# A change to a kernel

A Trainium2 kernel in Tile. Each change is traced through the code before it is run; then its result is given, and at the end why.

## The inputs

From the reference program:

~~~python
D_MODEL = 1024
BATCH = 1
SEQ = 256
DEPTH = 2
GRID_W = 64
CTX_LEN = 256
D_MIX = D_MODEL
F_GROUPS = 4
F_GROUP_DIM = 64
F_WIDTH = F_GROUPS * F_GROUP_DIM
MLA_HEADS = 8
QK_NOPE_DIM = 64
QK_ROPE_DIM = 32
V_HEAD_DIM = 64
MLA_WIDTH = MLA_HEADS * V_HEAD_DIM
Q_LORA_RANK = 256
KV_LORA_RANK = 128
CONV_WIDTH = D_MIX - F_WIDTH - MLA_WIDTH
CONV_KERNEL = 31
D_IN = F_WIDTH + Q_LORA_RANK + KV_LORA_RANK + QK_ROPE_DIM + 2 * CONV_WIDTH
SPLITS = (F_WIDTH,
          F_WIDTH + Q_LORA_RANK,
          F_WIDTH + Q_LORA_RANK + KV_LORA_RANK,
          F_WIDTH + Q_LORA_RANK + KV_LORA_RANK + QK_ROPE_DIM)
D_FF = 4 * D_MODEL
N_MOD = 6
ROPE_BASE = 10000.0
ROPE_AXIS_DIM = QK_ROPE_DIM // 2
ATTN_SCALE = (QK_NOPE_DIM + QK_ROPE_DIM) ** -0.5
Q_BLOCK = 128
EPS = 1e-6
DEPTH_2 = 1
N_BRANCH = 3
MIX_W = D_MODEL // 2
RWKV_HEAD = 64
RWKV_HEADS = MIX_W // RWKV_HEAD
RWKV_DECAY_RANK = 64
RWKV_A_RANK = 64
RWKV_G_RANK = 128
RWKV_GN_EPS = RWKV_HEAD * 1e-5
S5_GROUP = 16
def setup_inputs(seed=0):
    out = dict(first_inputs(seed))
    for name, value in second_inputs(seed + 1).items():
        if name != "x":
            out[name + "_2"] = value
    return out
def setup_inputs(seed=0):
    import zlib
    import numpy as np
    out = dict(_drawn_inputs(seed))
    spreads = {}
    factors = {'norm1_g': 3.886,
     'q_norm_g': 8.0,
     'kv_norm_g': 8.0,
     'b_dw': 8.0,
     'conv_ln_g': 4.95,
     'conv_ln_b': 8.0,
     'norm_mix_2': 3.165,
     'rw_w_up_2': 2.75,
     'rw_a0_2': 5.663,
     'rw_k_k_2': 64.0,
     'rw_k_a_2': 7.025,
     'rw_ln_w_2': 37.313,
     'rw_ln_b_2': 41.993,
     's5_a_re_2': 64.0,
     's5_a_im_2': 38.024,
     's5_b_re_2': 52.368,
     's5_b_im_2': 54.104,
     's5_c_re_2': 54.04,
     's5_c_im_2': 52.2,
     's5_log_step_2': 42.744,
     's5_b_glu_2': 64.0,
     'gla_norm_2': 7.646,
     'norm_mem_2': 8.0,
     'norm_xattn_2': 8.0,
     'norm_ffn_2': 17.091,
     'ffn_conv_b_2': 17.455,
     'norm_final_2': 7.968}
    for name, (base, spread) in spreads.items():
        noise = np.random.default_rng([zlib.crc32(name.encode()), seed]).standard_normal(out[name].shape)
        drawn = base * np.exp(spread * noise) if base else spread * noise
        out[name] = __import__('jax').numpy.asarray(drawn.astype(out[name].dtype))
    for name, factor in factors.items():
        out[name] = (out[name] * factor).astype(out[name].dtype)
    return out
~~~

## The kernel

This version passes the check below. Parts that the changes do not touch are left out, as marked.

~~~python
from contextlib import ExitStack, contextmanager
from types import SimpleNamespace
import numpy as np
import concourse.bacc as bacc
import concourse.bass as bass
import concourse.tile as tile
from concourse import mybir
from concourse.bass_utils import run_bass_kernel_spmd
F32 = mybir.dt.float32
F32R = mybir.dt.float32r
U32 = mybir.dt.uint32
AF = mybir.ActivationFunctionType
ALU = mybir.AluOpType
AX = mybir.AxisListType
PSUM = bass.MemoryType.PSUM
P = 128
T = 256
# ... lines 18 to 54 left out
    row = (n // 64).astype(np.float32)
# ... lines 56 to 86 left out
        at = 0
# ... lines 88 to 115 left out
    off, at = {}, 0
# ... lines 117 to 200 left out
        self.core, self.key, self.engine = core, key, engine
# ... lines 202 to 209 left out
        self.core, self.pool, self.bufs, self.slots = core, pool, bufs, {}
    def tile(self, shape, dt, tag=None, bufs=None, **kw):
        if tag is not None:
            kw.update(tag=tag, bufs=bufs or self.bufs)
        t = self.pool.tile(shape, dt, **kw)
        if tag is not None:
            used = self.core.used
            slots = self.slots.setdefault(tag, [])
            if len(slots) == kw["bufs"]:
                old = min(slots, key=lambda n: used.get(n, 0.0))
                slots.remove(old)
                used[t.name] = used.get(old, 0.0)
            slots.append(t.name)
        return t
# ... lines 224 to 231 left out
        self.columns = {}
# ... lines 233 to 241 left out
        row = ap.ap[0][0] or 1
# ... lines 243 to 290 left out
        at = max(self.clock[key], ready)
# ... lines 292 to 300 left out
        for ap, write in ops:
# ... lines 302 to 314 left out
        for ap, write in ops:
# ... lines 316 to 345 left out
    def sums(self, ones="ones"):
        g = self.g
        ps = g.psum("ax")
# ... lines 349 to 351 left out
class Early:
# ... lines 353 to 367 left out
    def shifts(self, blocks, pss):
# ... lines 369 to 371 left out
        V = g.nc.vector
# ... lines 373 to 377 left out
        sh = g.sm.tile([P, KD, 2, 2], F32R, tag="sh", bufs=1, name=g.nm("sh"))
        g.split(self.shift.rearrange("p i k -> p k i"), sh[:, :, 0], sh[:, :, 1])
        ps = g.psum("ax")
        for i, b in enumerate(blocks):
            for k, (wh, wl) in enumerate(b):
                g.nc.tensor.matmul(ps[:, 4 * i:4 * i + 4], wh, sh[:, k].rearrange("p q i -> p (q i)"), start=k == 0, stop=False,
                                   skip_group_check=True)
                g.nc.tensor.matmul(ps[:, 4 * i:4 * i + 2], wl, sh[:, k, 0], start=False, stop=k == KD - 1,
                                   skip_group_check=True)
# ... lines 387 to 398 left out
class Prog:
# ... lines 400 to 405 left out
        self.cp = pool
# ... lines 407 to 420 left out
    def c(self, name):
        p, o, n = C_OFF[name]
        return self.cst[p][:, o:o + n]
    def later(self, tile, after):
        self.nc.vector.tensor_copy(tile[:, 0:1], after[:, 0:1])
    def load_cst(self, part, pool, after=None):
# ... lines 427 to 450 left out
        if self.dump_to is not None and name in self.dump_to:
            self.nc.sync.dma_start(self.a[name], ap)
    def psum(self, tag="mm"):
        return self.ps.tile([P, 512], F32, tag=tag, bufs=self.nbanks[tag], name=self.nm(tag))
# ... lines 455 to 474 left out
        per = 1024 // wide
        per = per // kt * kt if kt <= per else (kt + 1) // 2 if wide == P else per
# ... lines 477 to 501 left out
        mm = self.nc.tensor.matmul
        mm(out, lh, rh, start=start, stop=False, **kw)
        mm(out, lh, rl, start=False, stop=False, **kw)
        mm(out, ll, rh, start=False, stop=stop, **kw)
# ... lines 506 to 509 left out
        at = 0
# ... lines 511 to 561 left out
        for _ in self.stream(jobs):
            pass
    def warm(self, after=None):
        t = self.sm.tile([P, 1], F32, tag="warm", bufs=1, name=self.nm("warm"))
        self.nc.scalar.activation(t, self.eps(4) if after is None else after, AF.Abs_reciprocal_sqrt, bias=self.eps(4))
# ... lines 567 to 603 left out
        for at in range(24):
# ... lines 605 to 629 left out
        for _ in range(n):
# ... lines 631 to 637 left out
    def scale1(self, mod, at, k=slice(None)):
# ... lines 639 to 646 left out
    def norm_mod(self, sq, mod, shift, streams, out, slot, early=None):
# ... lines 648 to 654 left out
        for k in range(KD):
            hi, lo = slot()
            t = self.tmp(n)
            if late:
                self.scale1(mod, shift + 1, slice(k, k + 1))
            for i in streams:
                s = slice(i * T, i * T + T)
                sh = mod[:, i, 8 * shift + k:8 * shift + k + 1]
                self.stt(t[:, s], self.x[k][:, s], s1[:, i, k:k + 1], r[:, s])
                nc.scalar.activation(hi[:, s], t[:, s], AF.Identity, bias=sh)
                self.stt(lo[:, s], t[:, s], sh, hi[:, s].bitcast(F32), ALU.add, ALU.subtract)
            out.append((hi, lo))
            yield
    def resid(self, mod, gate, streams, sq=None, early=None):
        def evac(m, ps):
            for i in streams:
                s = slice(i * T, i * T + T)
# ... lines 672 to 689 left out
    def memory(self):
# ... lines 691 to 693 left out
        ms = [self.tmp(T, "mem") for _ in range(KD)]
# ... lines 695 to 708 left out
        def keep(dst, ps):
            t = self.tmp(ps.shape[1], "kv")
            nc.scalar.copy(t, ps)
            nc.sync.dma_start(dst, t)
        def values():
            ps = [None]
            for ci in range(8):
                def load(ci=ci):
                    return self.wsplit(a["wv"][ci], 4, 1024, T)
                def run(wb, ci=ci):
                    if ci % 2 == 0:
                        ps[0] = self.psum("ax")
                    for k in range(4):
                        hi, lo = mn[4 * (ci % 2) + k]
                        for tau in range(2):
                            s = slice(tau * P, tau * P + P)
                            self.mm3(ps[0][:, tau * T:tau * T + T], hi[:, s], lo[:, s], *wb(k, 0), ci % 2 == k == tau == 0,
                                     ci % 2 == 1 and k == 3, skip_group_check=True)
# ... lines 727 to 730 left out
        def jobs():
            self.mark("mem.k")
            yield from self.jobs(a["wk"], KD, P, mn, T, lambda m, ps: keep(self.kd[:, m], ps[:, :T]), tag="ax")
# ... lines 734 to 749 left out
    def transposed(self, p, n):
        pt = self.psum("ax")
        for o in range(0, n, P):
            self.nc.tensor.transpose(pt[:, o:o + P], p[:, o:o + P], self.c("ident"))
# ... lines 754 to 761 left out
    def layer(self, l, sq):
        with self.banks(f"m{l}", mm=2, sc=2, ax=3), self.pool(f"tm{l}") as tp:
# ... lines 764 to 767 left out
        with ExitStack() as es:
            es.enter_context(self.banks(f"f{l}", mm=5, ax=2))
# ... lines 770 to 777 left out
    def mixer(self, l, sq):
# ... lines 779 to 786 left out
        names = ("u0", "u1", "ckv", "cq", "zf", "kv", "q")
# ... lines 788 to 803 left out
        def ev_in(m, ps):
# ... lines 805 to 813 left out
            elif k == "ckv":
                nc.scalar.copy(ckv, ps)
# ... lines 816 to 819 left out
            elif k[0] == "c":
                nc.scalar.copy(cq[j][:, :n], ps[:, :n])
                E["cq"].done = j == 1
            else:
                nc.scalar.copy(zf[j][:, :n], ps[:, :n])
# ... lines 825 to 833 left out
        def values_keys():
# ... lines 835 to 846 left out
            for tt in range(4):
                ps = self.psum()
                s = slice(tt * P, tt * P + P)
                self.mm3(ps, ckvn[0][:, s], ckvn[1][:, s], *wv, True, True)
                v = self.tmp(512, "v")
                nc.scalar.copy(v, ps)
# ... lines 853 to 870 left out
        def small(name, rhs, at):
            w = self.tm.tp.tile([P, 512], F32, tag=name, name=self.nm(name), bufs=1)
            self.later(w, zf[1])
            nc.sync.dma_start(w, a[f"{name}{l}"][0])
            yield
            for m in range(2):
                ps = self.psum("ax")
# ... lines 878 to 883 left out
        def fourier():
# ... lines 885 to 890 left out
            for tt in range(n // P):
                ps = self.psum("ax")
# ... lines 893 to 896 left out
                nc.scalar.copy(t, ps)
                ab.append(t)
                yield []
            for j in range(2):
                ps = self.psum("ax")
# ... lines 902 to 910 left out
                nc.scalar.copy(yf[j][:, :n], ps[:, :n])
                yield
            yield from end
        def conv():
# ... lines 915 to 930 left out
            ps = self.psum("ax")
# ... lines 932 to 947 left out
        def proj(pr):
            if pr % 2 == 0:
                pair_w["q"] = self.wsplit(a[f"w_uq{l}"][pr // 2], 2, 1024)
            wq = pair_w["q"]
            for e in range(2):
                hd = 2 * pr + e
# ... lines 954 to 961 left out
            self.mm3(ps, *wkv[0](0, pr), ckvn[0], ckvn[1], True, True)
            for e in range(2):
                kt_ = kts[2 * (pr % 2) + e]
                self.split(ps[64 * e:64 * e + 64, :], kt_[0:64, 0, :], kt_[0:64, 1, :])
        units = [(pr, si, qt, e) for pr in range(4) for si in streams for qt in range(2) for e in range(2)]
        per = len(units) // 4
        st = [{} for _ in units]
        def scores(t):
            pr, si, qt, e = units[t]
            if t % per == per - 3 and pr < 3:
                proj(pr + 1)
            q, kk = qs[2 * pr + e], kts[2 * (pr % 2) + e]
            k0 = 0 if si == 0 else 2
            nk = (4 - k0) * P
            f = slice(si * T + qt * P, si * T + qt * P + P)
# ... lines 977 to 982 left out
        def turn(t):
# ... lines 984 to 986 left out
            nc.scalar.copy(st[t]["pt"][:, :nk], pts[:, :nk])
        def values(t):
            pr, si, qt, e = units[t]
            if e == 0:
                return
            if t % per == 1:
                po[pr] = self.psum()
            k0, nk, f = (st[t][q] for q in ("k0", "nk", "f"))
            for kt in range(nk // P):
                for e in range(2):
                    hd = 2 * pr + e
                    nc.tensor.matmul(po[pr][64 * e:64 * e + 64, f], vt[k0 + kt][:, hd * 64:hd * 64 + 64],
                                     st[t - 1 + e]["pt"][:, kt * P:kt * P + P], start=kt == 0,
                                     stop=kt == nk // P - 1, tile_position=(0, 64 * e))
            if t % per == per - 1:
                cat[2 + pr] = slot()
                self.split(po[pr][:, :n], *cat[2 + pr])
        def attention():
# ... lines 1005 to 1007 left out
            for _ in range(4):
# ... lines 1009 to 1044 left out
        if l:
            for _ in filler.gen:
                pass
        for k in range(8):
            self.dump(f"cat{l}_{k}", cat[k][0].bitcast(F32))
# ... lines 1050 to 1063 left out
    def mlp(self, l, sq):
# ... lines 1065 to 1095 left out
        for _ in self.norm_mod(sq, mod, 3, streams, h, slot, self.early):
            next(first)
        self.mark(f"L{l}.mlp")
        for _ in first:
# ... lines 1100 to 1107 left out
        for qd in range(4):
            if qd < 3:
                for _ in up(qd + 1):
# ... lines 1111 to 1118 left out
        for k in range(8):
            self.dump(f"xl{l}_{k}", self.x[k])
        return sq
    def block1(self):
# ... lines 1123 to 1126 left out
        with ExitStack() as es:
# ... lines 1128 to 1136 left out
            cc = self.v("cc").rearrange("p (k i) -> p k i", i=2)
            self.cs = self.c1.tile([P, KD, 32], F32, name="cs")
            nc.vector.memset(self.cs, 0.0)
            nc.scalar.activation(self.cs[:, :, 0:2], cc, AF.Silu)
# ... lines 1141 to 1162 left out
        ps = sq.sums()
# ... lines 1164 to 1219 left out
    def halves(i):
        return slice(64 * (i % 2), 64 * (i % 2) + 64)
    def rwkv_in(self, h, done):
        nc = self.nc
        cp = self.rw
        mu = self.v("rw_mu")
        self.mark("rw.in")
        prs = [cp.tile([P, 2, T], F32, name=f"rw_in{q}") for q in range(7)]
        sh = [prs[i // 2][:, i % 2, :] for i in range(14)]
        def ev(m, ps):
            i = (12, 4, 5, 6, 7, 0, 1, 2, 3, 8, 9, 10, 11, 13)[m]
            t = sh[i]
# ... lines 1232 to 1235 left out
        self.rw_sh = prs, sh
        yield from self.jobs(self.a["w2_rw"], KD, P, h, T, ev, lead=2, early=self.early, lead2=1)
    def rwkv(self, out, ins):
        wa_, k_, r_, v_, all_ = ins
        yield wa_
        prs, sh = self.rw_sh
        nc = self.nc
        V = nc.vector
        mm = nc.tensor.matmul
        a = self.a
        cp = self.rw
        A3 = "p (c t) -> p c t"
        H3 = "p (h t) -> p h t"
        hp = cc_ = self.halves
        self.mark("rw.prep")
        r, k, v, wa, gd = sh[0:4], sh[4:8], sh[8:12], sh[12], sh[13]
        flat = [t.rearrange("p e t -> p (e t)") for t in prs]
        quads = [cp.tile([P, 1024], F32, name=f"rw_m{q}") for q in range(6)]
        tiles = [t[:, e * 512:e * 512 + 512] for t in quads for e in range(2)]
        half = [t[:, e * T:e * T + T] for t in tiles for e in range(2)]
        Tk = [cp.tile([P, 2, 512], F32, name=f"rw_tok{q}") for q in range(3)]
        Bt, Kt, Vt = Tk
        wup = Bt[:, 0, :]
        nc.sync.dma_start(wup, a["rw_up"])
        nc.scalar.activation(wa[0:64, :], wa[0:64, :], AF.Tanh)
        E = Kt.rearrange("p a b -> p (a b)")
        dec = cp.tile([P, 4, 4], F32, name="rw_dec")
        sig, av = half[0:4], half[4:8]
        for j in range(4):
            s = slice(j * P, j * P + P)
            pw = self.psum("ax")
            mm(pw[:, :T], wup[0:64, s], wa[0:64, :], start=True, stop=True)
            nc.scalar.activation(sig[j], pw[:, :T], AF.Sigmoid, bias=self.v("rw_w0")[:, j:j + 1])
            pq = self.psum("ax")
            mm(pq[:, :T], wup[64:128, s], wa[64:128, :], start=True, stop=True)
            nc.scalar.activation(av[j], pq[:, :T], AF.Sigmoid, bias=self.v("rw_a0")[:, j:j + 1])
            yield
        def tokens(q, src):
            for tau in range(2):
                pt = self.psum("ax")
                for j in range(4):
                    nc.tensor.transpose(pt[:, j * P:j * P + P], src[j][:, tau * P:tau * P + P], self.c("ident"))
                nc.scalar.copy(Tk[q][:, tau, :], pt)
        kkc = self.v("rw_k_k")
        yield k_
        cs, en, sq, rs = (half[8 + 4 * i:12 + 4 * i] for i in range(4))
        for j in range(4):
            V.tensor_tensor_scan(cs[j], self.c("scanm"), sig[j], 0.0, op0=ALU.mult, op1=ALU.add)
            nc.scalar.activation(sq[j], k[j], AF.Square, scale=kkc[:, j:j + 1])
        yield
        for p in range(2):
            pn = self.psum("ax")
            for j in range(2):
                mm(pn[:, j * T:j * T + T], self.c("blk"), sq[2 * p + j], start=True, stop=True)
            nc.scalar.activation(tiles[10 + p], pn, AF.Ln, bias=self.eps(1))
        yield []
        nc.scalar.activation(quads[5], quads[5], AF.Exp, scale=-0.5)
        for t in (quads[3], E):
            self.later(t, quads[5])
# ... lines 1295 to 1301 stand in the diff
            e_ = E[:, j * T:j * T + T].rearrange(A3, t=64)
            kac = self.v("rw_k_a")[:, j:j + 1]
            self.stt(rs[j], k[j], kkc[:, j:j + 1], rs[j])
            V.tensor_mul(sq[j], rs[j], av[j])
            V.tensor_scalar(av[j], av[j], kac, self.ka1[:, j:j + 1], op0=ALU.mult, op1=ALU.add)
            V.tensor_mul(av[j], k[j], av[j])
            V.tensor_mul(K[j], av[j], en[j])
            V.tensor_copy(AR[j][:, :, 0, 0], rs[j].rearrange(A3, t=64)[:, :, 0])
            V.tensor_mul(AR[j][:, :, 0, 1:64], rs[j].rearrange(A3, t=64)[:, :, 1:64], e_[:, :, 0:63])
            V.tensor_mul(AR[j][:, :, 1, :], r[j].rearrange(A3, t=64), e_)
            self.stt(av[j], r[j], self.v("rw_r_k")[:, j:j + 1], av[j])
            V.tensor_mul(B[j], sq[j], en[j])
            yield
        tokens(0, B)
        tokens(1, K)
        yield v_
        tokens(2, v)
        for p in range(2):
            pb = self.psum("ax")
            for j in range(2):
                mm(pb[:, j * T:j * T + T], self.c("blk"), av[2 * p + j], start=True, stop=True)
            V.tensor_mul(flat[4 + p], pb, flat[4 + p])
        yield all_
        nc.scalar.activation(gd, gd, AF.Sigmoid)
        yield self.ins
        yield []
        def bc(name, lo=0, n=8):
            return self.c(name)[:, lo:lo + 64].unsqueeze(1).to_broadcast([P, n, 64])
        self.mark("rw.mat")
        Ls, Ts, Us, MG = [], [], [], []
        for par in range(2):
            hr = slice(64 * par, 64 * par + 64)
            L = tiles[10 + par]
            pl = self.psum("ax")
            for tau in range(2):
                for j in range(4):
                    o = (4 * tau + j) * 64
                    for cc in range(2):
                        c = 2 * tau + cc
                        mm(pl[cc_(c), o:o + 64], AR[j][hr, c, 0, :], B[j][hr, c * 64:c * 64 + 64], start=True, stop=True)
            nc.scalar.copy(L, pl)
            yield []
            tms, u0 = tiles[par], tiles[2 + par]
            t3, u3 = tms.rearrange(H3, t=64), u0.rearrange(H3, t=64)
            V.tensor_mul(t3, L.rearrange(H3, t=64), bc("lv0n"))
            V.tensor_add(t3, t3, bc("eye64"))
            gm, hm, m_ = (t.rearrange(H3, t=64) for t in tiles[4 + 3 * par:7 + 3 * par])
            for src, lo, up in ((B, gm, None), (K, hm, m_)):
                for tau in range(2):
                    pp = self.psum("ax").rearrange("p (h e t) -> p h e t", h=4, e=2)
                    for j in range(4):
                        for cc in range(2):
                            c = 2 * tau + cc
                            mm(pp[cc_(c), j, :, :], src[j][hr, c * 64:c * 64 + 64], AR[j][hr, c, :, :],
                               start=True, stop=True)
                    qs = slice(4 * tau, 4 * tau + 4)
                    if up is None:
                        V.tensor_mul(u3[:, qs, :], pp[:, :, 0, :], bc("lv0tn", n=4))
                    else:
                        V.tensor_mul(up[:, qs, :], pp[:, :, 0, :], bc("up_s", n=4))
                    V.tensor_mul(lo[:, qs, :], pp[:, :, 1, :], bc("up_i", n=4))
                    yield []
            V.tensor_add(u3, u3, bc("eye64"))
            Ls.append(L)
            Ts.append(tms)
            Us.append(u0)
            MG.append((m_, gm, hm))
        def prod(lhs, rhs):
            p_ = self.psum("ax")
            for q in range(8):
                for cc in range(2):
                    f = slice(q * 64, q * 64 + 64)
                    mm(p_[cc_(cc), f], lhs[cc_(cc), f], rhs[cc_(cc), f], start=True, stop=True)
            return p_
        for l in range(5):
            ys = []
            for par in range(2):
                ll, y = flat[par], flat[2 + par]
                nc.gpsimd.tensor_mul(ll.rearrange(H3, t=64), Ls[par].rearrange(H3, t=64), bc("lv", 64 * l))
                py = prod(ll, Us[par])
                nc.scalar.copy(y, py)
                ys.append(y)
            yield [ys[0]]
            for par in range(2):
# ... lines 1386 to 1459 stand in the diff
            pm = self.psum("ax")
            mm(pm, self.c("blk"), Yp[p], start=True, stop=True)
            self.stt(Yp[p], pm, -1.0 / 64, Yp[p], ALU.mult, ALU.add)
            nc.scalar.activation(sq[p], Yp[p], AF.Square)
        yield
        for p in range(2):
            pm = self.psum("ax")
            mm(pm, self.c("blk"), sq[p], start=True, stop=True)
            nc.scalar.activation(rs[p], pm, AF.Ln, bias=self.eps(2), scale=1.0 / 64)
        nc.scalar.activation(quads[2], quads[2], AF.Exp, scale=-0.5)
        for p in range(2):
            V.tensor_mul(Yp[p], Yp[p], rs[p])
            for j in (2 * p, 2 * p + 1):
                V.tensor_scalar(Y[j], Y[j], self.v("rw_ln_w")[:, j:j + 1], self.v("rw_ln_b")[:, j:j + 1],
                                op0=ALU.mult, op1=ALU.add)
            V.tensor_add(Yp[p], Yp[p], flat[4 + p])
            V.tensor_mul(Yp[p], Yp[p], tiles[p])
        yield
        for j in range(4):
            self.dump(f"y_rw{j}", Y[j])
            out.append(Y[j])
    def columns2(self, after):
        nc = self.nc
        V = nc.vector
        pp = self.pre
        def t16(name, n=16):
            return pp.tile([P, n], F32, name="pre_" + name)
        self.mu1, self.ka1 = t16("mu1", 14), t16("ka1", 4)
        self.later(self.mu1, after)
        self.later(self.ka1, after)
        V.tensor_scalar(self.mu1, self.v("rw_mu"), -1.0, 1.0, op0=ALU.mult, op1=ALU.add)
        V.tensor_scalar(self.ka1, self.v("rw_k_a"), -1.0, 1.0, op0=ALU.mult, op1=ALU.add)
        ar, ai, ls = self.v("s5_a_re"), self.v("s5_a_im"), self.v("s5_ls")
        dt, mag, ang, k, h, sn, cs_ = (t16(n) for n in ("dt", "mag", "ang", "k", "h", "sn", "cs"))
        tmp = t16("tmp")
        self.later(dt, after)
# ... lines 1496 to 1501 left out
        V.tensor_scalar(k, k, magic, None, op0=ALU.subtract)
# ... lines 1503 to 1512 left out
        V.tensor_scalar(cs_, h, -2.0, 1.0, op0=ALU.mult, op1=ALU.add)
        nr, ni, den, fr, fi = dt, ang, k, t16("fr"), t16("fi")
        V.tensor_mul(nr, mag, cs_)
# ... lines 1516 to 1529 left out
        powers = [(cs_, sn)]
        for q in range(7):
            pr, pi = powers[-1]
            nr, ni = t16(f"pr{q + 1}"), t16(f"pi{q + 1}")
            V.tensor_mul(nr, pr, pr)
            V.tensor_mul(tmp, pi, pi)
            V.tensor_sub(nr, nr, tmp)
            self.stt(ni, pr, 2.0, pi)
            powers.append((nr, ni))
        pw = pp.tile([P, 4, 2, 16], F32, name="pre_pw")
        V.tensor_mul(pw[:, 0, 0], mag, cs_)
# ... lines 1541 to 1543 left out
        for at, q in ((1, 1), (3, 2)):
# ... lines 1545 to 1555 left out
    def s5_tables(self):
        nc = self.nc
        V = nc.vector
        m4, pw, powers, fr, fi = self.s5_pre
        cp = self.s5t
        tab = cp.tile([P, 2, 16, 64], F32, name="s5_tab")
# ... lines 1562 to 1566 left out
        frb, fib = (t.unsqueeze(2).to_broadcast([P, 16, 32]) for t in (fr, fi))
        cf = cp.tile([P, 2, 16, 32], F32, name="s5_cf")
# ... lines 1569 to 1579 left out
        for q, (pr, pi) in enumerate(powers):
            w = 1 << q
            prb = pr.unsqueeze(2).to_broadcast([P, 16, w])
            pib = pi.unsqueeze(2).to_broadcast([P, 16, w])
# ... lines 1584 to 1596 left out
    def s5(self, u, cp, ready):
        nc = self.nc
        V = nc.vector
        mm = nc.tensor.matmul
        m4, pw, tab, cf = self.s5_tab
        self.mark("s5.core")
        bw = cp.tile([P, 2, 4, P], F32, name="s5_b")
        bt = cp.tile([P, 2, 16, 32], F32, name="s5_bt")
# ... lines 1605 to 1610 left out
        m1, m2, m3, m_ = (scratch() for _ in range(4))
        zs = [scratch() for _ in range(4)]
        J4 = "p (j t) -> p j t"
        ins = [bw]
        for l in range(3):
            pps = []
            for e in range(2):
                pps.append(self.psum("fx"))
                wide = zs[2 * (l % 2) + e]
                nc.scalar.copy(wide.rearrange("p (j q c) -> p j q c", j=4, q=4),
                               pw[:, l, e].rearrange("p (q j) -> p j q", q=4).unsqueeze(3).to_broadcast([P, 4, 4, 32]))
                for jj in range(4):
                    mm(pps[e][:, jj * P:jj * P + P], wide[:, jj * P:jj * P + P], self.c("ident"), start=True, stop=True)
            yield
            t = cp.tile([P, 2, 4, P], F32, name=f"s5_in{l}")
# ... lines 1626 to 1636 left out
        d0 = cp.tile([P, 4, 64], F32, name="s5_d0")
        E4 = "p (j e t) -> p j e t"
        Z4 = "p (e j t) -> p e j t"
        for h in range(2):
            qs = (2 * h, 2 * h + 1)
            pj = [self.psum("fx") for _ in qs]
            for jj in range(4):
                for part in range(2):
                    for s in range(4):
                        for q, ps in zip(qs, pj):
                            r = slice(32 * q, 32 * q + 32)
                            for e in range(2):
                                hr = slice(64 * e, 64 * e + 64)
                                o = (2 * jj + part) * 64
                                mm(ps[hr, o:o + 64], ins[3 - s][r, part, jj, hr], u[jj][r, s * 64:s * 64 + 64],
                                   start=s == 0, stop=s == 3, tile_position=(32 * q, 64 * e))
                yield []
            for q, ps in zip(qs, pj):
                js = slice(4 * q, 4 * q + 4)
                co, si = (tab[:, e, js, :].unsqueeze(2).to_broadcast([P, 4, 2, 64]) for e in range(2))
# ... lines 1657 to 1663 left out
                V.tensor_mul(d0, self.c("scanm").rearrange(J4, t=64), m4[:, js].unsqueeze(2).to_broadcast([P, 4, 64]))
# ... lines 1665 to 1669 left out
                co, si = (tab[:, e, js, :].unsqueeze(1).to_broadcast([P, 2, 4, 64]) for e in range(2))
# ... lines 1671 to 1676 left out
        py = [self.psum("fx") for _ in range(2)]
        def to(q, jj, a, b):
            o = jj % 2 * T
            return py[jj // 2][32 * q:32 * q + 32, o + a:o + b]
        cl = cf
        other = cp.tile([P, 2, 16, 32], F32, name="s5_cl")
        for l in range(5):
            if l:
                ar, ai = (pw[:, 0, e].unsqueeze(2).to_broadcast([P, 16, 32]) for e in range(2))
# ... lines 1686 to 1694 left out
                for jj in range(4):
                    for part in range(2):
                        for q in range(4):
                            mm(to(q, jj, (l - 1) * 64 + 1, l * 64), cl[:, part, 4 * q + jj, :],
                               zs[q].rearrange(Z4, e=2, j=4)[:, part, jj, 0:63], start=False,
                               stop=l == 4 and part == 1, tile_position=(0, 32 * q), skip_group_check=True)
            if l < 4:
                pk = self.psum("ax")
# ... lines 1703 to 1707 left out
                kl = cp.tile([P, 4, 32], F32, tag="s5_k", bufs=2, name=self.nm("s5_k"))
                nc.scalar.copy(kl.rearrange("p j t -> p (j t)"), pk[:, :P])
                yield
                for jj in range(4):
                    for q in range(4):
                        r = slice(32 * q, 32 * q + 32)
                        mm(to(q, jj, l * 64, T), kl[r, jj, :], u[jj][r, 0:T - l * 64], start=l == jj % 2 == 0, stop=False,
                           tile_position=(32 * q, 32 * q), skip_group_check=True)
                yield []
        yield
        for jj in range(4):
            t = (m1, m2, m3, m_)[jj][:, :T]
            self.stt(t, u[jj], self.v("s5_d")[:, jj:jj + 1], py[jj // 2][:, jj % 2 * T:jj % 2 * T + T], ALU.mult, ALU.add)
            nc.scalar.activation(u[jj].rearrange("p (c s) -> p s c", s=4), t.rearrange("p (s c) -> p s c", s=4),
                                 AF.Gelu_apprx_tanh)
    def s5_glu(self, u, res):
        nc = self.nc
        ys = []
        for jj in range(4):
            hi, lo = self.hl(T, True)
            self.split(u[jj], hi, lo)
            ys.append((hi, lo))
# ... lines 1730 to 1737 left out
        return self.jobs(self.a["w2_glu"], 4, 256, ys, T, ev)
    def gla_in(self, h, cp, done):
# ... lines 1740 to 1742 left out
        gku = cp.tile([P, T], F32, name="gk_up")
        nc.sync.dma_start(gku, a["gk_up"])
        gkd = cp.tile([P, T], F32, name="gla_gkd")
        qk = [cp.tile([P, T], F32, name=f"gla_qk{m}") for m in range(4)]
        go = [cp.tile([P, T], F32, name=f"gla_go{m}") for m in range(4)]
        vt = [cp.tile([P, 512], F32, name=f"gla_v{tau}") for tau in range(2)]
        self.gla_t = gku, gkd, qk, go, vt
        gqk = [gkd] + qk
        yield from self.jobs(a["w2_gqk"], KD, P, h, T, lambda m, ps: nc.scalar.copy(gqk[m], ps[:, :T]))
        vps = []
        for ci in range(4):
            def load(ci=ci):
                return self.wsplit(a["w2_gv"][ci], 2, 1024, 512)
            def run(wb, ci=ci):
                if ci == 0:
                    vps.extend(self.psum() for _ in range(2))
                for k in range(2):
                    hi, lo = h[2 * ci + k]
                    for tau in range(2):
                        s = slice(tau * P, tau * P + P)
                        self.mm3(vps[tau], hi[:, s], lo[:, s], *wb(k, 0), ci == 0 and k == 0, ci == 3 and k == 1)
                if ci == 3:
                    for tau in range(2):
                        nc.scalar.copy(vt[tau], vps[tau])
# ... lines 1767 to 1772 left out
    def gla(self, cp, out, ins):
        yield ins
        nc = self.nc
        V = nc.vector
        mm = nc.tensor.matmul
        gku, gkd, qk, go, vt = self.gla_t
        hp = cc_ = self.halves
        self.mark("gla.prep")
        pz = self.psum("fx")
        for i in range(2):
            mm(pz[:, i * T:i * T + T], gku[0:16, i * P:i * P + P], gkd[0:16, :], start=True, stop=True)
        z, az = (cp.tile([P, 512], F32, name="gla_" + q) for q in ("z", "az"))
        for i in range(2):
            nc.scalar.activation(z[:, i * T:i * T + T], pz[:, i * T:i * T + T], AF.Identity,
# ... lines 1787 to 1791 left out
        cs = cp.tile([P, 2, 4, 64], F32, name="gla_cs")
# ... lines 1793 to 1795 left out
        eb = cp.tile([P, 2, 4, 64], F32, name="gla_eb")
# ... lines 1797 to 1801 left out
        for i in range(2):
            V.tensor_sub(e4[:, i], cs[:, i, :, 63:64].to_broadcast([P, 4, 64]), cs[:, i])
# ... lines 1804 to 1810 left out
        at = cp.tile([P, 2, 4, P], F32, name="gla_att")
# ... lines 1812 to 1814 left out
        for tau in range(2):
            for i in range(2):
                o = (2 * tau + i) * P
                nc.tensor.transpose(pt[:, o:o + P], kd[i][:, tau * P:tau * P + P], self.c("ident"))
        kt = cs.rearrange("p i c t -> p i (c t)")
        nc.scalar.copy(kt, pt.rearrange("p (a b) -> p a b", a=2))
        self.mark("gla.core")
        for par in range(2):
            hr = slice(64 * par, 64 * par + 64)
            pa = self.psum("fx")
            for c in range(4):
                for i in range(2):
                    o = ((c // 2) * 2 + i) * 64
                    s = slice(c * 64, c * 64 + 64)
                    mm(pa[cc_(c), o:o + 64], ki[i][hr, s], qd[i][hr, s], start=True, stop=True)
            for cc in range(2):
                r = slice(64 * cc, 64 * cc + 64)
                for tau in range(2):
                    V.copy_predicated(at[r, tau, par::2, r],
                                      self.c("up_i")[r].bitcast(U32).unsqueeze(1).to_broadcast([64, 2, 64]),
                                      pa[r, tau * P:tau * P + P].rearrange("p (i t) -> p i t", i=2))
            yield
        S = [None]
        for c in range(3):
            pu = self.psum("fx")
            tau = c // 2
            for hd in range(4):
                mm(pu[hp(hd), (hd // 2) * P:(hd // 2) * P + P], kt[cc_(c), tau, hd * 64:hd * 64 + 64],
                   vt[tau][cc_(c), hd * P:hd * P + P], start=True, stop=True)
            Sn = cp.tile([P, 4, P], F32, name=f"gla_S{c}")
            nc.gpsimd.memset(Sn, 0.0)
            for hd in range(4):
                r, i = hp(hd), hd // 2
                if c:
                    self.stt(Sn[r, hd], S[-1][r, hd], eb[r, i, c, 63:64], pu[r, i * P:i * P + P], ALU.mult, ALU.add)
                else:
                    V.tensor_copy(Sn[r, hd], pu[r, i * P:i * P + P])
            S.append(Sn)
            yield []
        for hd in range(4):
            yield
            po = self.psum("fx")
            for tau in range(2):
                mm(po[:, tau * P:tau * P + P], vt[tau][:, hd * P:hd * P + P], at[:, tau, hd, :], start=True, stop=False,
                   skip_group_check=True)
                for cc in range(2):
                    c = 2 * tau + cc
                    if c:
                        mm(po[:, c * 64:c * 64 + 64], S[c][:, hd, :], qd[hd // 2][:, c * 64:c * 64 + 64], start=False,
                           stop=cc == 1, skip_group_check=True)
            ov = self.tmp(T, "go")
            nc.scalar.copy(ov, po[:, :T])
# ... lines 1867 to 1886 left out
        V = self.nc.vector
# ... lines 1888 to 1896 left out
    def mixer2(self):
        nc = self.nc
        a = self.a
        with ExitStack() as es:
# ... lines 1901 to 1908 left out
            rin = [Chain() for _ in range(5)]
# ... lines 1910 to 1912 left out
            def inputs():
                def s5_in():
                    def ev(m, ps):
                        nc.scalar.copy(u[m].rearrange("p (s c) -> p c s", s=4),
# ... lines 1917 to 1935 left out
            cp = self.es.enter_context(self.pool("cst", side="right"))
            self.load_cst("c", cp)
            with self.pool("s5", side="right") as sp:
                def s5_():
                    yield from self.s5(u, sp, sin)
                def fill():
# ... lines 1942 to 1944 left out
                    yield from self.gates(h, 1, cp)
# ... lines 1946 to 1951 left out
                    yield from self.gates(h, 2, cp)
# ... lines 1953 to 1956 left out
                    yield from self.gates(h, 0, cp)
# ... lines 1958 to 1987 left out
    def xattn(self):
# ... lines 1989 to 1991 left out
        ms = [self.hl(T) for _ in range(KD)]
# ... lines 1993 to 2000 left out
        vt = [vt[tau::2] for tau in range(2)]
# ... lines 2002 to 2017 left out
        for _ in self.norm2(self.x2, g, sq, h, early):
            next(qs)
        self.mark("xa.q")
        for _ in qs:
# ... lines 2022 to 2025 left out
        st = [{} for _ in units]
        pt = {}
        def scores(t):
            hd, qt = units[t]
            sc = st[t]["sc"] = self.psum("sc")
            s = slice(qt * P, qt * P + P)
# ... lines 2032 to 2037 left out
        def turn(t):
            hd, qt = units[t]
            if qt == 0:
                pt[hd] = [self.hlt(T) for _ in range(2)]
            s = slice(qt * P, qt * P + P)
# ... lines 2043 to 2045 left out
        def values(t):
# ... lines 2047 to 2049 left out
            for dt in range(2):
                po = self.psum()
                for kt in range(2):
                    v = vt[kt][hd]
                    s = slice(dt * P, dt * P + P)
# ... lines 2055 to 2058 left out
        for _ in self.pipeline(len(units), ((1, probs), (0, scores), (2, turn), (3, values))):
# ... lines 2060 to 2069 left out
    def ffn(self, sq):
# ... lines 2071 to 2092 left out
        for _ in self.norm2(self.x2, self.v("norm_ffn"), sq, h, self.early):
            next(up)
        self.mark("ffn.up")
        for _ in up:
# ... lines 2097 to 2102 left out
    def block2(self):
        with ExitStack() as es:
            with self.es2, self.weights("mx", 3, 1024, 2) as self.w, self.banks("mix", mm=2, ax=4, fx=2):
# ... lines 2106 to 2108 left out
            es.enter_context(self.banks("xa", mm=3, sc=2, ax=3))
# ... lines 2110 to 2158 left out
~~~

## The check

Each version is built for the chip and then run in the instruction-level simulator with its race detector on. The run must end, and the outputs must be finite and agree with the reference within bounds. A version can fail by a data race, a semaphore race, a deadlock, NaN or inf, wrong values, a read of memory that it has not written, or a refusal by the build. The simulator fills memory that was never written with NaN and refuses most reads of bytes that still belong to an earlier tile. Tile gives a tile its slot at its first write; tiles of one tag take their slots in the order in which the code first writes them, while other ready work may be reordered; a deadlock over slots is found when the kernel is built.

## Change 1, to the kernel above

~~~diff
--- before.py
+++ after.py
@@ -1295,7 +1295,8 @@
         nc.scalar.activation(quads[3], quads[2], AF.Exp, scale=DECAY)
         nc.scalar.activation(E, quads[2], AF.Exp, scale=-DECAY)
         nc.scalar.copy(dec, E.rearrange("p (j c t) -> p j c t", j=4, t=64)[:, :, :, 63])
-        AR = [cp.tile([P, 4, 2, 64], F32, name=f"rw_AR{j}") for j in range(4)]
+        ARs = cp.tile([P, 4, 4, 2, 64], F32, name="rw_AR")
+        AR = [ARs[:, j] for j in range(4)]
         yield r_
         B, K = r, k
         for j in range(4):
@@ -1386,74 +1387,117 @@
                 tms, u0, y = Ts[par], Us[par], ys[par]
                 if l < 4:
                     pt_ = prod(y, tms)
-                pu_ = prod(tms, y)
-                if l < 4:
+                    pu_ = prod(tms, y)
                     V.tensor_sub(tms, tms, pt_)
                     V.tensor_sub(u0, u0, pu_)
+                    yield [Us[0] if par else ys[1]]
                 else:
-                    V.tensor_sub(u0, pu_, u0)
-                yield [Us[0] if par else ys[1]]
+                    pt_ = prod(y, tms)
+                    V.tensor_sub(tms, pt_, tms)
+                    yield [] if par else [ys[1]]
         self.mark("rw.state")
-        Sp = [t.rearrange("p (j e t) -> p j e t", j=4, e=2) for t in tiles[10:12]]
-        for q in range(2):
-            nc.gpsimd.memset(Sp[q], 0.0)
+        At, MV = flat[0:2], flat[2:4]
+        for tau in range(2):
+            pt_ = self.psum("ax")
+            for j in range(4):
+                for cc in range(2):
+                    mm(pt_[cc_(cc), j * P:j * P + P], AR[j][:, 2 * tau + cc, 0, :], self.c("ident"), start=True, stop=True)
+            nc.scalar.copy(At[tau], pt_)
+            pv = self.psum("ax")
+            for hd in range(8):
+                f = slice(hd * 64, hd * 64 + 64)
+                for cc in range(2):
+                    mm(pv[cc_(cc), f], MG[hd % 2][0][cc_(cc), 4 * tau + hd // 2, :], Vt[cc_(cc), tau, f], start=True,
+                       stop=True)
+            nc.scalar.copy(MV[tau], pv)
+            yield []
+        UB, UG = (tiles[2], tiles[10]), (tiles[3], tiles[11])
+        yield [Ts[1]]
+        for tau in range(2):
+            for out_, rhs in ((UB, None), (UG, 1)):
+                pu_ = self.psum("ax")
+                for hd in range(8):
+                    f = slice(hd * 64, hd * 64 + 64)
+                    q = 4 * tau + hd // 2
+                    for cc in range(2):
+                        r = cc_(cc)
+                        mm(pu_[r, f], Ts[hd % 2][r, q * 64:q * 64 + 64], MG[hd % 2][rhs][r, q, :] if rhs else Bt[r, tau, f],
+                           start=True, stop=True)
+                if rhs:
+                    nc.scalar.copy(out_[tau], pu_)
+                else:
+                    V.tensor_copy(out_[tau], pu_)
+        yield [UB[0], UB[1]]
+        Rt = tiles[4].rearrange("p (c j t) -> p c j t", c=2, j=4)
+        Ss = [None] + [t.rearrange("p (j t) -> p j t", j=4) for t in (tiles[7][:, :T], tiles[7][:, T:], sh[12])]
+        pq = [self.psum("ax") for _ in range(2)]
+        pS = [pq[0][:, :T], pq[1][:, :T], pq[0][:, T:]]
+        def each(c):
+            for hd in range(8):
+                yield hp(hd), hd // 2, cc_(c), c // 2, slice(hd * 64, hd * 64 + 64)
+        def q_(c):
+            for hp_, j, r, tau, f in each(c):
+                o = pS[c][hp_, j * 64:j * 64 + 64]
+                mm(o, UB[tau][r, f], MV[tau][r, f], start=c < 2 and j == 0, stop=False, skip_group_check=True)
+                mm(o, Kt[r, tau, f], Vt[r, tau, f], start=False, stop=c == 0, skip_group_check=True)
+        q_(0)
+        V.tensor_mul(Ss[1], pS[0].rearrange("p (j t) -> p j t", j=4), dec[:, :, 0:1].to_broadcast([P, 4, 64]))
+        q_(1)
+        q_(2)
+        for c in (1, 2):
+            pr = self.psum("ax")
+            for hp_, j, r, tau, f in each(c):
+                mm(pr[hp_, j * 64:j * 64 + 64], At[tau][r, f], UB[tau][r, f], start=True, stop=True)
+            V.tensor_add(Rt[:, c - 1], pr[:, :T].rearrange("p (j t) -> p j t", j=4), bc("eye64", n=4))
+        yield [Rt]
+        def next_(c):
+            for hp_, j, r, tau, f in each(c):
+                mm(pS[c][hp_, j * 64:j * 64 + 64], Rt[hp_, c - 1, j, :], Ss[c][hp_, j, :], start=False, stop=True,
+                   skip_group_check=True)
+            V.tensor_mul(Ss[c + 1], pS[c].rearrange("p (j t) -> p j t", j=4), dec[:, :, c:c + 1].to_broadcast([P, 4, 64]))
+        next_(1)
+        yield [UG[1]]
+        for b in (1, 2, 3):
+            pz = self.psum("ax")
+            for hp_, j, r, tau, f in each(b):
+                mm(pz[hp_, j * 64:j * 64 + 64], At[tau][r, f], UG[tau][r, f], start=True, stop=True)
+            V.tensor_add(ARs[:, :, b, 1, :], ARs[:, :, b, 1, :], pz[:, :T].rearrange("p (j t) -> p j t", j=4))
+        yield []
+        py = [self.psum("ax").rearrange("p (j c t) -> p j c t", j=4, c=2) for _ in range(2)]
+        for c in (0, 2, 1, 3):
+            for hp_, j, r, tau, f in each(c):
+                o = py[c % 2][hp_, j, c // 2, :]
+                mm(o, MV[tau][r, f], UG[tau][r, f], start=c < 2 and j == 0, stop=False, skip_group_check=True)
+                mm(o, Vt[r, tau, f], MG[hp_.start // 64][2][r, 4 * tau + j, :], start=False, stop=True,
+                   skip_group_check=True)
+            if c == 2:
+                yield []
+        yield [Ss[2]]
+        next_(2)
         Y = sh[0:4]
         G = half[0:4]
-        gup = flat[0]
+        gup = tiles[4]
+        self.later(gup, Ss[3][:, 0])
         nc.sync.dma_start(gup, a["rw_gup"])
+        yield [Ss[3], ARs]
+        ps = self.psum("ax"), self.psum("ax")
+        for c in (1, 2, 3):
+            o = ps[c // 3][:, c % 3 // 2 * T:c % 3 // 2 * T + T]
+            for hp_, j, r, tau, f in each(c):
+                mm(o[hp_, j * 64:j * 64 + 64], Ss[c][hp_, j, :], AR[j][hp_, c, 1, :], start=True, stop=True)
+        for p in range(2):
+            yp = flat[p].rearrange("p (j c t) -> p j c t", j=2, c=4)
+            for i in range(2):
+                nc.scalar.copy(yp[:, :, i::2], py[i][:, 2 * p:2 * p + 2])
+            for c in (1, 2, 3):
+                o = ps[c // 3][:, c % 3 // 2 * T:c % 3 // 2 * T + T].rearrange("p (j t) -> p j t", j=4)
+                V.tensor_add(yp[:, :, c], yp[:, :, c], o[:, 2 * p:2 * p + 2])
+        yield [gup]
         for j in range(4):
             pg = self.psum("ax")
             mm(pg[:, :T], gup[:, j * P:j * P + P], gd, start=True, stop=True)
             nc.scalar.copy(G[j], pg[:, :T])
-        for c in range(4):
-            tau, cs_ = c // 2, cc_(c)
-            S, Sn = Sp[c % 2], Sp[(c + 1) % 2]
-            px = self.psum("ax")
-            for hd in range(8):
-                o = px[cs_, hd * 64:hd * 64 + 64]
-                q = 4 * tau + hd // 2
-                if c:
-                    mm(o, AR[hd // 2][:, c, 0, :], S[:, hd // 2, hd % 2, :], start=True, stop=False)
-                mm(o, MG[hd % 2][0][cs_, q, :], Vt[cs_, tau, hd * 64:hd * 64 + 64], start=c == 0, stop=True)
-            xn, sa = flat[2], flat[3]
-            nc.scalar.copy(xn[cs_, :], px[cs_, :])
-            yield
-            pa = self.psum("ax")
-            for hd in range(8):
-                q = (4 * tau + hd // 2) * 64
-                f = slice(hd * 64, hd * 64 + 64)
-                mm(pa[cs_, f], Us[hd % 2][cs_, q:q + 64], xn[cs_, f], start=True, stop=True)
-            nc.scalar.copy(sa[cs_, :], pa[cs_, :])
-            yield
-            if c < 3:
-                pS = self.psum("ax")
-                for hd in range(8):
-                    f = slice(hd * 64, hd * 64 + 64)
-                    o = pS[hp(hd), (hd // 2) * 64:(hd // 2) * 64 + 64]
-                    mm(o, Bt[cs_, tau, f], sa[cs_, f], start=True, stop=False)
-                    mm(o, Kt[cs_, tau, f], Vt[cs_, tau, f], start=False, stop=True)
-                p3 = pS[:, :T].rearrange("p (j t) -> p j t", t=64)
-                for e in range(2):
-                    hr = slice(64 * e, 64 * e + 64)
-                    dc = dec[hr, :, c:c + 1].to_broadcast([64, 4, 64])
-                    so = Sn[hr, :, e, :]
-                    if c:
-                        V.tensor_add(so, S[hr, :, e, :], p3[hr])
-                        V.tensor_mul(so, so, dc)
-                    else:
-                        V.tensor_mul(so, p3[hr], dc)
-            py = self.psum("ax")
-            for hd in range(8):
-                f = slice(hd * 64, hd * 64 + 64)
-                q = 4 * tau + hd // 2
-                o = py[hp(hd), (hd // 2) * 64:(hd // 2) * 64 + 64]
-                if c:
-                    mm(o, S[:, hd // 2, hd % 2, :], AR[hd // 2][:, c, 1, :], start=True, stop=False)
-                mm(o, sa[cs_, f], MG[hd % 2][1][cs_, q, :], start=c == 0, stop=False)
-                mm(o, Vt[cs_, tau, f], MG[hd % 2][2][cs_, q, :], start=False, stop=True)
-            for j in range(4):
-                nc.scalar.copy(Y[j][:, c * 64:c * 64 + 64], py[:, j * 64:j * 64 + 64])
-            yield
+        yield [flat[0], flat[1]]
         self.mark("rw.out")
         Yp, sq, rs = flat[0:2], tiles[2:4], tiles[4:6]
         for p in range(2):
~~~

### Trace

1. Diff inventory.
 - Four `rw_AR{j}` tiles become one `ARs` [P,4,4,2,64], with `AR[j] = ARs[:, j]`.
 - The last level (l=4) updates `tms` instead of `u0`.
 - `Sp` and its memsets go. `At` = flat[0:2] and `MV` = flat[2:4] come in through ax banks.
 - `UB` = tiles 2,10 and `UG` = tiles 3,11.
 - `Rt` = tiles[4]. `Ss[1..3]` = the halves of tiles[7], and sh[12].
 - `pq` is two ax banks holding three state sums. `pr`, `pz`, `py` and `ps` are also ax.
 - `gup` moves from flat[0] to tiles[4].
 - Y is assembled in flat[0:2] from `py` plus `ps`.

2. ARs. Four tiles of 4·2·64·4 = 2048 B equal one of 8192 B, so there is no growth. `AR[j][:, :, 0, 0]`, `0, 1:64` and `1, :` cover every byte for j=0..3 before the first matmul. `ARs[:, :, b, 1, :]` is [P,4,64], matching `pz[:, :T]` split j=4.

3. Does the sign survive at level 4? Earlier levels compute T − yᵀT and U − Tᵀy, both from the old `tms`, as the two `prod` calls precede the subtractions. Formerly `u0 = pu_ - u0` gave −U. Now `tms = pt_ - tms` gives −T. `Us` is still read at l=4 by `prod(ll, Us[par])` at its l=3 value, which is right, and nothing needs a final U. Closed.

4. Algebra. The old code had X = A·S + M·V, sa = −T·X, S' = dec·(S + Bᵀsa + KᵀV) and y = SᵀR + saᵀG + VᵀH. The new `UB` is `Ts`ᵀ·Bt = (−T)ᵀB, so UBᵀX = Bᵀsa. `UG` = (−T)ᵀG, so XᵀUG = saᵀG. `pr` = AtᵀUB plus `eye64`, used as lhsT, applies I + UBᵀA. `pz` = AᵀUG added to R gives the corrected read-out. `q_` adds UBᵀMV + KᵀV. Every term is accounted for, and chunk 0 has no S term.

5. Layout of `At`. `AR[j][:, c, 0, :]` is [128 k, 64 t]. With the identity the output is [64 t, 128] at columns j·128, so head hd=2j+e sits at hd·64. For hd=5, j=2, e=1, the column is 256+64=320=5·64. Rows `cc_(cc)` with tau give c=2tau+cc. `each(c)` reads the same places.

6. Tile reuse.
 - `B, K = r, k` lie in flat[0:4]. Their last reads are in the matrix and token stages, and the level loop already overwrote those tiles with `ll` and `y`.
 - Last read of `y` at l=4 is `prod(y, tms)`, earlier in the code than `MV`'s copy.
 - tiles 2,3 are `Us` and 10,11 are `Ls`; both are dead after level 4.
 - `gm` is tiles[4] and tiles[7] for the two parities, last read as rhs for `UG`; `Rt` and `Ss` are written afterwards.
 - `hm` is tiles 5 and 8, `m_` is 6 and 9, untouched until `py` has read `hm`.
 - sh[12] is `wa`, last read in the `wup` matmuls; `gd` is sh[13], a separate half.
 Tile orders the remaining write-after-read pairs.

7. Does the bank sharing in `pq` break accumulation? In q_(0), hd=0 has `start` on partitions 0-63 and hd=1 on 64-127, so all four quadrants of pq[0] have their bits cleared once. hd=2 (j=1) finds clear bits and overwrites; the `Kt` matmul then adds. `Ss[1]` is read from columns 0:256. q_(2) uses `start=False` on columns 256:512, whose bits have stayed clear since q_(0), so its first matmul overwrites and its second adds. q_(1) starts pq[1] itself. next_(1) and next_(2) use `start=False` on set bits and add. This agrees with the zero-region rule of the Trainium skill's "PSUM — Partial Sum Buffer". Closed.

8. The same test for `py`, order 0,2,1,3: c=0 starts bank 0 on both partition halves at j=0, c=2 writes other columns with clear bits; c=1 starts bank 1, c=3 follows. The second matmul per column block adds. `pr`, `pz` and `ps` groups are single matmuls, so a later `start` clears bits but not data.

9. Do different row tiles write one bank and quadrant together? That is a collision per the same page, and Tile leaves it unguarded. q_(0) and q_(2) both contract rows 0-63; q_(1) in pq[1] contracts 64-127. `py[0]` takes c=0,2 (rows 0-63), `py[1]` c=1,3 (rows 64-127). Each `pr` and `pz` has its own bank. In `ps`, row half and output half are both `hp_`. The exceptions are next_(1), output 0-63 from row tile 0, where q_(1) used row tile 64, and next_(2), output 64-127 from row tile 64, where q_(0) and q_(2) used row tile 0. It reads `Rt`, whose add waits for `pr` matmuls issued after q_(1), and the Trainium skill's "TensorE: Matmul & The Clock Gate" says MATMULs complete in program order. next_(2) waits on `Ss[2]`, later still. Closed by data dependence.

10. Can the ax slots lock? Mix gives ax=4. After q_(1), pq takes 2, leaving 2 for `pr`. next_(1) releases pq[1]. `pz` rotates beside pq[0]. `py` makes three held, with one over. next_(2) needs no new bank and releases pq[0]; then `py` 2 + `ps` 2 = 4. Neither next_ waits on a new slot, so the holders always finish. `pk` in s5 is copied by `kl` before the next printed yield. The other generators' holds are in left-out lines.

11. Y assembly. `ps[c // 3]` with offset `c % 3 // 2 * T` gives c=1: bank 0, 0; c=2: bank 0, 256; c=3: bank 1, 0. `yp` is j=2, c=4, t=64, so column j·256+c·64 matches the old `Y[j][:, c*64:...]`. The copies for i=0,1 fill c=0,2 and 1,3 before the adds. `At` in flat[0:2] was last read by `pz`.

12. gup. `self.later(gup, Ss[3][:, 0])` takes [P,64] and column 0:1. The DMA overwrites tiles[4] after the last `Rt` read, in next_(2). `G` in tiles[0:2] overwrites `Ts`, last read for `UB`/`UG`. `rs` = tiles[4:6] and `sq` = tiles[2:4] are written after `gup`, `hm`, `UB[0]` and `UG[0]` are finished.

13. Operands. Each new vector add or multiply has one PSUM input. No GpSimd op gets PSUM. The `r` rebound in the UB loop was already captured by `B`, and `out` keeps its name since `out_` is used. `yield [Ss[3], ARs]` hands a tile to a reader partly left out; nothing printed shows it refused.

14. Numerics. B's large scaling was present before and `dec` removes it row by row. Reassociation changes rounding within fp32, including in `Rt`, without a visible new range. Some margin risk remains.

15. Weighing. No step reached a failure. The riskiest new access is q_(2)/next_(2) accumulating in the bank already read for `Ss[1]`; `start=c < 2 and j == 0` plus the untouched bits of columns 256:512 close it. Residual risk is rounding and slot pressure from left-out generators. The forecast is a pass.

Verdict before the run: it passes the check (chance of passing: 83 in 100).

### Result

The version passed the check. It also gave the right result on a Trainium2 chip.

## Why change 1 passed

A near version failed with a data race:

~~~text
PsumBankConflict: PSUM bank conflict (core 0): PE WRITE(ax_1997_12817) and the earlier PE WRITE(ax_1997_12817) both use PSUM bank 1, partitions 0-31, and nothing orders them: the earlier instruction is PE instruction #7740 and engine PE is only synchronized with PE instructions through #7690. PSUM collision: two Tensor Engine matmuls from different row tiles (stationary operands at SBUF partitions 0 and 64, tiling mode 64x64) write the same PSUM bank quadrant (partitions 0-63 and 0-63) without ordering. The PE array runs different row tiles of one tiling mode concurrently; on trn2 this is NRT error 1004 (PSUM_COLLISION) at 4 or more fp32 columns per matmul and silently wrong sums at 1-2 colu [cut]
~~~

From that version to this one:

~~~diff
--- before.py
+++ after.py
@@ -1432,5 +1432,5 @@
         Ss = [None] + [t.rearrange("p (j t) -> p j t", j=4) for t in (tiles[7][:, :T], tiles[7][:, T:], sh[12])]
         pq = [self.psum("ax") for _ in range(2)]
-        pS = [pq[0][:, :T], pq[0][:, T:], pq[1][:, :T]]
+        pS = [pq[0][:, :T], pq[1][:, :T], pq[0][:, T:]]
         def each(c):
             for hd in range(8):
@@ -1439,5 +1439,5 @@
             for hp_, j, r, tau, f in each(c):
                 o = pS[c][hp_, j * 64:j * 64 + 64]
-                mm(o, UB[tau][r, f], MV[tau][r, f], start=c != 1 and j == 0, stop=False, skip_group_check=True)
+                mm(o, UB[tau][r, f], MV[tau][r, f], start=c < 2 and j == 0, stop=False, skip_group_check=True)
                 mm(o, Kt[r, tau, f], Vt[r, tau, f], start=False, stop=c == 0, skip_group_check=True)
         q_(0)
@@ -1451,17 +1451,28 @@
             V.tensor_add(Rt[:, c - 1], pr[:, :T].rearrange("p (j t) -> p j t", j=4), bc("eye64", n=4))
         yield [Rt]
-        for c in (1, 2):
+        def next_(c):
             for hp_, j, r, tau, f in each(c):
                 mm(pS[c][hp_, j * 64:j * 64 + 64], Rt[hp_, c - 1, j, :], Ss[c][hp_, j, :], start=False, stop=True,
                    skip_group_check=True)
             V.tensor_mul(Ss[c + 1], pS[c].rearrange("p (j t) -> p j t", j=4), dec[:, :, c:c + 1].to_broadcast([P, 4, 64]))
-            yield [UG[1]] if c == 1 else []
-            if c == 1:
-                for b in (1, 2, 3):
-                    pz = self.psum("ax")
-                    for hp_, j, r, tau, f in each(b):
-                        mm(pz[hp_, j * 64:j * 64 + 64], At[tau][r, f], UG[tau][r, f], start=True, stop=True)
-                    V.tensor_add(ARs[:, :, b, 1, :], ARs[:, :, b, 1, :], pz[:, :T].rearrange("p (j t) -> p j t", j=4))
-                yield [Ss[2]]
+        next_(1)
+        yield [UG[1]]
+        for b in (1, 2, 3):
+            pz = self.psum("ax")
+            for hp_, j, r, tau, f in each(b):
+                mm(pz[hp_, j * 64:j * 64 + 64], At[tau][r, f], UG[tau][r, f], start=True, stop=True)
+            V.tensor_add(ARs[:, :, b, 1, :], ARs[:, :, b, 1, :], pz[:, :T].rearrange("p (j t) -> p j t", j=4))
+        yield []
+        py = [self.psum("ax").rearrange("p (j c t) -> p j c t", j=4, c=2) for _ in range(2)]
+        for c in (0, 2, 1, 3):
+            for hp_, j, r, tau, f in each(c):
+                o = py[c % 2][hp_, j, c // 2, :]
+                mm(o, MV[tau][r, f], UG[tau][r, f], start=c < 2 and j == 0, stop=False, skip_group_check=True)
+                mm(o, Vt[r, tau, f], MG[hp_.start // 64][2][r, 4 * tau + j, :], start=False, stop=True,
+                   skip_group_check=True)
+            if c == 2:
+                yield []
+        yield [Ss[2]]
+        next_(2)
         Y = sh[0:4]
         G = half[0:4]
@@ -1469,21 +1480,17 @@
         self.later(gup, Ss[3][:, 0])
         nc.sync.dma_start(gup, a["rw_gup"])
-        py = [self.psum("ax") for _ in range(2)]
-        def to(hp_, j, c):
-            return py[j // 2][hp_, j % 2 * T + c * 64:j % 2 * T + c * 64 + 64]
-        for cp_ in range(2):
-            for c in (cp_, cp_ + 2):
-                for hp_, j, r, tau, f in each(c):
-                    q = 4 * tau + j
-                    e = hp_.start // 64
-                    mm(to(hp_, j, c), MV[tau][r, f], UG[tau][r, f], start=c == 0 and j % 2 == 0, stop=False,
-                       skip_group_check=True)
-                    mm(to(hp_, j, c), Vt[r, tau, f], MG[e][2][r, q, :], start=False, stop=c == 0, skip_group_check=True)
-            yield []
+        yield [Ss[3], ARs]
+        ps = self.psum("ax"), self.psum("ax")
         for c in (1, 2, 3):
+            o = ps[c // 3][:, c % 3 // 2 * T:c % 3 // 2 * T + T]
             for hp_, j, r, tau, f in each(c):
-                mm(to(hp_, j, c), Ss[c][hp_, j, :], AR[j][hp_, c, 1, :], start=False, stop=True, skip_group_check=True)
+                mm(o[hp_, j * 64:j * 64 + 64], Ss[c][hp_, j, :], AR[j][hp_, c, 1, :], start=True, stop=True)
         for p in range(2):
-            nc.scalar.copy(flat[p], py[p])
+            yp = flat[p].rearrange("p (j c t) -> p j c t", j=2, c=4)
+            for i in range(2):
+                nc.scalar.copy(yp[:, :, i::2], py[i][:, 2 * p:2 * p + 2])
+            for c in (1, 2, 3):
+                o = ps[c // 3][:, c % 3 // 2 * T:c % 3 // 2 * T + T].rearrange("p (j t) -> p j t", j=4)
+                V.tensor_add(yp[:, :, c], yp[:, :, c], o[:, 2 * p:2 * p + 2])
         yield [gup]
         for j in range(4):
~~~

The risk is two TensorE row tiles writing one PSUM bank quadrant with nothing ordering them. `each(c)` takes the contraction rows from `cc_(c)`: partitions 0-63 for even c, 64-127 for odd c.

The near version had `pS = [pq[0][:, :T], pq[0][:, T:], pq[1][:, :T]]`, so `q_(0)` (rows 0-63) and `q_(1)` (rows 64-127) both wrote `pq[0]`. Between those two stands the vector multiply that reads `pS[0]`, and Tile orders accesses of two engines to one bank of a tensor, so that pair was probably ordered. Its `py` banks, chosen by `j // 2`, also took every c: even c first, then odd c, with only `yield []` between, and then the read-out by `Ss[c]`. The message names stationary operands at partitions 0 and 64 in one bank and not the line; the printed code points to `py`.

This version has `pS = [pq[0][:, :T], pq[1][:, :T], pq[0][:, T:]]` and `py[c % 2]`, so each bank receives one parity from these matmuls. The read-out by `Ss[c]`, whose rows follow `hp_`, moved out of `py` into separate `ps` banks, where contraction half equals output half. The change of row tile left inside `pq` is `next_`, whose rows follow `hp_`. `next_(1)` reads `Rt`, which the vector add writes after `pr` matmuls issued behind `q_(1)`; `next_(2)` needs `Ss[2]`, later still. MATMULs complete in program order (the Trainium skill, "TensorE: Matmul & The Clock Gate"), so those waits cover the earlier writes.

The rule against such writes stands in the message and in "PSUM — Partial Sum Buffer".

The trace in hindsight. The forecast was right. Step 9 decided it: it asked the row-tile question and closed it by parity and by `Rt` and `Ss[2]`.

Step 10's "next_(1) releases pq[1]" is right: the multiply by `dec` that writes `Ss[2]` is the last reader of `pq[1]`, and it is inside `next_(1)`.

Steps 10 and 13 leaned on left-out lines for other generators' bank holds and for the reader of `yield [Ss[3], ARs]`. The pass, here and on the chip, settles the slot doubt of step 10 and the rounding doubt of step 14 for the inputs run.

To carry over. When sums with different contraction partitions are packed into one PSUM bank, list for each bank quadrant the stationary start partition of every matmul of one tiling mode, and require a wait that covers the earlier matmul, or an explicit drain, wherever it changes.
